# A change to a kernel

A Trainium2 kernel in raw Bass. Each change is traced through the code before it is run; then its result is given, and at the end why.

## The inputs

From the reference program:

~~~python
D_MODEL = 1024
BATCH = 1
SEQ = 2048
DEPTH = 1
DEC_BATCH = 8
DEC_SEQ = 4
PAST_LEN = 16384
PAGE_SIZE = 128
R_HEADS = 4
R_DK = 128
R_DV = 128
M_HEADS = 4
M_DK = 128
M_DV = 128
R_WIDTH = R_HEADS * R_DV
M_WIDTH = M_HEADS * M_DV
MIX_WIDTH = R_WIDTH + M_WIDTH
M_CONV = 4
FF_CONV = 3
D_FF = 2816
CHUNK = 128
ROPE_THETA = 10000.0
RMS_EPS = 1e-6
GN_EPS = 1e-5
IN_WIDTHS = (R_HEADS * R_DK, R_HEADS * R_DK, R_WIDTH, R_WIDTH,
             M_HEADS * M_DK, M_HEADS * M_DK, M_WIDTH, M_WIDTH, M_HEADS, M_HEADS)
IN_COLS = sum(IN_WIDTHS)
MCONV_CH = 2 * M_HEADS * M_DK
kernel_name = 'hymba_retnet_mlstm_convffn_adaln_step'
_drawn_inputs = setup_inputs
def setup_inputs(seed: int = 0) -> dict:
    key = jax.random.key(seed)
    ks = jax.random.split(key, 32)
    def nrm(k, shape, scale):
        return jax.random.normal(k, shape, jnp.float32) * scale
    return {
        'x_prompt': nrm(ks[0], (BATCH, SEQ, D_MODEL), 1.0),
        'x_sample': nrm(ks[1], (DEC_BATCH, DEC_SEQ, D_MODEL), 1.0),
        'c_prompt': nrm(ks[2], (BATCH, D_MODEL), 1.0),
        'c_sample': nrm(ks[3], (DEC_BATCH, D_MODEL), 1.0),
        'state_ret': nrm(ks[4], (DEPTH, DEC_BATCH, R_HEADS, R_DK, R_DV), 1.0),
        'state_mlstm_C': nrm(ks[5], (DEPTH, DEC_BATCH, M_HEADS, M_DK, M_DV), 1.0),
        'state_mlstm_n': nrm(ks[6], (DEPTH, DEC_BATCH, M_HEADS, M_DK), 0.5),
        'state_mlstm_m': nrm(ks[7], (DEPTH, DEC_BATCH, M_HEADS), 1.0),
        'state_mconv': nrm(ks[8], (DEPTH, DEC_BATCH, M_CONV - 1, MCONV_CH), 1.0),
        'state_ffconv': nrm(ks[9], (DEPTH, DEC_BATCH, FF_CONV - 1, D_FF), 1.0),
        'w_ada': nrm(ks[10], (DEPTH, D_MODEL, 6 * D_MODEL), D_MODEL ** -0.5),
        'b_ada': nrm(ks[11], (DEPTH, 6 * D_MODEL), 0.02),
        'norm1_w': 1.0 + nrm(ks[12], (DEPTH, D_MODEL), 0.02),
        'norm2_w': 1.0 + nrm(ks[13], (DEPTH, D_MODEL), 0.02),
        'w_in': nrm(ks[14], (DEPTH, D_MODEL, IN_COLS), D_MODEL ** -0.5),
        'b_igate': nrm(ks[15], (DEPTH, M_HEADS), 0.1),
        'b_fgate': jnp.linspace(3.0, 6.0, M_HEADS, dtype=jnp.float32)[None, :]
                   + nrm(ks[16], (DEPTH, M_HEADS), 0.1),
        'mconv_w': nrm(ks[17], (DEPTH, M_CONV, MCONV_CH), M_CONV ** -0.5),
        'mconv_b': nrm(ks[18], (DEPTH, MCONV_CH), 0.02),
        'ret_norm_w': 1.0 + nrm(ks[19], (DEPTH, R_WIDTH), 0.02),
        'mlstm_norm_w': 1.0 + nrm(ks[20], (DEPTH, M_WIDTH), 0.02),
        'w_out': nrm(ks[21], (DEPTH, MIX_WIDTH, D_MODEL), MIX_WIDTH ** -0.5),
        'w_up': nrm(ks[22], (DEPTH, D_MODEL, 2 * D_FF), D_MODEL ** -0.5),
        'ffconv_w': nrm(ks[23], (DEPTH, FF_CONV, D_FF), FF_CONV ** -0.5),
        'ffconv_b': nrm(ks[24], (DEPTH, D_FF), 0.02),
        'w_down': nrm(ks[25], (DEPTH, D_FF, D_MODEL), D_FF ** -0.5),
        'final_w': 1.0 + nrm(ks[26], (D_MODEL,), 0.02),
    }
def setup_inputs(seed=0):
    import zlib
    import numpy as np
    out = dict(_drawn_inputs(seed))
    spreads = {}
    factors = {'norm2_w': 3.072,
     'b_igate': 8.0,
     'ret_norm_w': 8.0,
     'mlstm_norm_w': 8.0,
     'ffconv_b': 6.871,
     'final_w': 2.748}
    for name, (base, spread) in spreads.items():
        noise = np.random.default_rng([zlib.crc32(name.encode()), seed]).standard_normal(out[name].shape)
        drawn = base * np.exp(spread * noise) if base else spread * noise
        out[name] = __import__('jax').numpy.asarray(drawn.astype(out[name].dtype))
    for name, factor in factors.items():
        out[name] = (out[name] * factor).astype(out[name].dtype)
    return out
~~~

## The kernel

This version passes the check below. Parts that the changes do not touch are left out, as marked.

~~~python
from contextlib import ExitStack
import numpy as np
import concourse.bass as bass
from concourse import mybir
ALU = mybir.AluOpType
ACT = mybir.ActivationFunctionType
AX = mybir.AxisListType
F32 = mybir.dt.float32
F16 = mybir.dt.float16
I32 = mybir.dt.int32
MAX_OVER_PARTITIONS = bass.bass_isa.ReduceOp.max
P = 128
D = 1024
KC = D // P
SEQ, CH = 2048, 128
NCH = SEQ // CH
DB, DS = 8, 4
NS = DB * DS
NT = SEQ + NS
H, HD = 4, 128
W = H * HD
NC9 = 1 + DB
# ... lines 23 to 25 left out
RMS_EPS, GN_EPS = 1e-6, 1e-5
# ... lines 27 to 31 left out
class Steps:
    def __init__(self, eng, sem, base=0):
        self.eng, self.sem, self.base, self.n = eng, sem, base, 0
    def then(self, ins):
        self.n += 1
        ins.then_inc(self.sem, 1)
        self.eng.wait_ge(self.sem, self.base + self.n)
# ... lines 39 to 62 left out
class Core:
    def __init__(self, nc, ctx, io):
        self.nc, self.ctx, self.io = nc, ctx, io
        self.ident = self.sb(ctx, "identity", [P, P])
        self.vec = self.sb(ctx, "vec", [P, V_END])
        self.vec2 = self.sb(ctx, "vec2", [P, V2_END])
        self.ab = self.sb(ctx, "ab", [P, 2, 2, KC, NC9])
        self.mscale = self.sb(ctx, "mscale", [P, 2])
        self.minv = self.sb(ctx, "minv", [P, 2])
        self.hinv = self.sb(ctx, "hinv", [P, 2])
        self.w_gate = self.sb(ctx, "w_gate", [P, 2, KC, P], F16)
        self.inv_in = self.sb(ctx, "inv_in", [P, 5])
        self.inv_mls = self.sb(ctx, "inv_mls", [P, 4])
        self.inv_out = self.sb(ctx, "inv_out", [P, 2])
        self.wp_mls = nc.dram_tensor("w_mls_parts", [4, P, 2, KC, 512], F16, kind="Internal").ap()
        self.wp_out = nc.dram_tensor("w_out_parts", [2, P, 2, KC, 512], F16, kind="Internal").ap()
        self.h1 = nc.dram_tensor("h1_parts", [NCH + 1, P, 2, KC, P], F16, kind="Internal").ap()
        self.g = nc.dram_tensor("gates_ada", [2, NC9, D], F32, kind="Internal").ap()
        self.y = nc.dram_tensor("mixed", [NT, D], F32, kind="Internal").ap()
        self.x1 = nc.dram_tensor("x_mid", [NT, D], F32, kind="Internal").ap()
        self.aT = nc.dram_tensor("act_cols", [FB, P, NT], F32, kind="Internal").ap()
    def sb(self, ctx, name, shape, dt=F32):
        return ctx.enter_context(self.nc.sbuf_tensor(name, shape, dt))
    def ps(self, ctx, name, shape):
        return ctx.enter_context(self.nc.psum_tensor(name, shape, F32))
    def sem(self, name):
        self.sems.append(self.nc.alloc_semaphore(name=name))
        return self.sems[-1]
# ... lines 91 to 99 left out
def power_of_two(nc, steps, big, scale, inverse, bits):
    steps.then(nc.vector.tensor_scalar(bits, big.bitcast(I32), 23, None, ALU.logical_shift_right))
    steps.then(nc.vector.tensor_scalar(bits, bits, 40, 230, ALU.max, ALU.min))
    steps.then(nc.vector.tensor_scalar(scale.bitcast(I32), bits, -1, 268, ALU.mult, ALU.add))
    steps.then(nc.vector.tensor_scalar(scale.bitcast(I32), scale.bitcast(I32), 23, None, ALU.logical_shift_left))
    steps.then(nc.vector.tensor_scalar(inverse.bitcast(I32), bits, -14, None, ALU.add))
    steps.then(nc.vector.tensor_scalar(inverse.bitcast(I32), inverse.bitcast(I32), 23, None, ALU.logical_shift_left))
class CutWeights:
    def __init__(self, core, ctx, name, blocks, size, inv=None):
        self.core, self.nc, self.blocks = core, core.nc, blocks
        self.raw = core.sb(ctx, f"{name}_raw", [P, 2, size])
        n = len(blocks)
        self.red = core.sb(ctx, f"{name}_red", [P, 3, n])
        self.inv = core.sb(ctx, f"{name}_inv", [P, n]) if inv is None else inv
        self.bits = core.sb(ctx, f"{name}_bits", [P, n], I32)
        self.landed = [core.sem(f"{name}_raw_in{u}") for u in range(2)]
        self.maxed, self.all_maxed = core.sem(f"{name}_maxed"), core.sem(f"{name}_all_maxed")
        self.scaled, self.hi_cut, self.lo_cut = core.sem(f"{name}_scaled"), core.sem(f"{name}_hi_cut"), core.sem(f"{name}_lo_cut")
        self.steps = core.sem(f"{name}_steps")
# ... lines 119 to 127 left out
        sp.dma_start(self.view(b), self.blocks[b][0], allow_slow_non_contiguous=True).then_inc(self.landed[b % 2], 16)
# ... lines 129 to 137 left out
        steps = Steps(dve, self.steps, 6 * b)
# ... lines 139 to 149 left out
class PrepareWeights:
    def __init__(self, core, ctx, name, src, parts, inv, raw=None):
        self.nc, self.src, self.parts, self.inv = core.nc, src, parts, inv
        self.raw = core.sb(ctx, f"{name}_raw", [P, KC, 512]) if raw is None else raw
        self.cut = core.sb(ctx, f"{name}_cut", [P, 2, KC, 512], F16)
        self.red, self.bits = core.sb(ctx, f"{name}_red", [P, 4]), core.sb(ctx, f"{name}_bits", [P, 1], I32)
        self.carrier = core.sb(ctx, f"{name}_carrier", [1, 1])
        self.landed, self.maxed, self.all_maxed = (core.sem(f"{name}_{n}") for n in ("raw_in", "maxed", "all_maxed"))
        self.scaled, self.hi_cut, self.lo_cut, self.parts_free = (core.sem(f"{name}_{n}") for n in ("scaled", "hi_cut", "lo_cut", "parts_free"))
        self.steps = core.sem(f"{name}_steps")
    def start(self, dve):
        self.nc.vector.memset(self.carrier[:], 0.0).then_inc(self.parts_free, 16)
    def load_raw(self, sp, b):
        sp.wait_ge(self.lo_cut, b)
        sp.dma_start(self.raw[:], self.src[b]).then_inc(self.landed, 16)
# ... lines 165 to 168 left out
        steps = Steps(dve, self.steps, 6 * b)
# ... lines 170 to 174 left out
    def reduce(self, pool, b):
        pool.wait_ge(self.maxed, b + 1)
        self.nc.gpsimd.tensor_tensor(self.carrier[:], self.carrier[:], self.carrier[:], ALU.add)
# ... lines 178 to 190 left out
def modulate(nc, core, which, out, src, T, steps):
    f, g = (core.ab[:, which, q, :, 1:NC9] if T == NS else core.ab[:, which, q, :, 0:1] for q in range(2))
    out, src = out[:, :, 0:T], src[:, :, 0:T]
    if T == NS:
        out, src = (a.rearrange("p k (b u) -> p k b u", u=DS) for a in (out, src))
        f, g = (a.unsqueeze(3).broadcast_to([P, KC, DB, DS]) for a in (f, g))
    else:
# ... lines 198 to 203 stand in the diff
    w = core.w_ret = core.sb(ctx, "w_ret", [P, 2, KC, 4 * W], F16)[:]
    wg = core.w_gate.rearrange("p j k (a n) -> p j k a n", a=2)[:, :, :, :, 0:H]
    win = core.io["w_in"][0].rearrange("(k p) n -> p k n", p=P)
# ... lines 207 to 212 stand in the diff
        rows = core.sb(ctx, "rows", [P, 2, P])
        crow = core.sb(ctx, "crow", [NC9, D])
        cth = core.sb(ctx, "cth", [NC9, D])
        cT = core.sb(ctx, "cT", [P, KC, NC9])
        NB, HALF = 4, 512
        wa = core.sb(ctx, "wa", [P, NB, KC, HALF])
        mrow = core.sb(ctx, "mrow", [NC9, 12, HALF])
        mod = core.sb(ctx, "mod", [P, 6, KC, NC9])
# ... lines 221 to 224 left out
        p_mod = core.ps(ctx, "p_mod", [NC9, NB, HALF])
        p_col = core.ps(ctx, "p_col", [P, 6, KC, NC9])
        small, c_in = core.sem("ada_small"), core.sem("c_in")
        wa_in, wa_used = [core.sem(f"wa_in{u}") for u in range(NB)], core.sem("wa_used")
        vecs_turned, vecs_here = core.sem("vecs_turned"), core.sem("vecs_here")
        c_tanh, c_silu, c_turned, c_here = core.sem("c_tanh"), core.sem("c_silu"), core.sem("c_turned"), core.sem("c_here")
        mod_here, mod_turned, g_out = core.sem("mod_here"), core.sem("mod_turned"), core.sem("g_out")
        dve_steps, bound_here, bound_all, gates_zero = core.sem("ada_steps"), core.sem("bound_here"), core.sem("bound_all"), core.sem("gates_zero")
# ... lines 233 to 239 left out
        def _(sp):
            sp.dma_start(crow[0:1, :], io["c_prompt"]).then_inc(c_in, 16)
            sp.dma_start(crow[1:NC9, :], io["c_sample"]).then_inc(c_in, 16)
# ... lines 243 to 245 left out
            for name, n in (("b_ada", 48), ("norm1_w", 8), ("norm2_w", 8), ("mconv_w", 32), ("mconv_b", 8)):
                src = io[name][0]
                src = src.rearrange("j (a b) -> (j a) b", b=P) if name == "mconv_w" else src.rearrange("(a b) -> a b", b=P)
                sp.dma_start(rows[at:at + n, 0, :], src).then_inc(small, 16)
                at += n
# ... lines 251 to 256 stand in the diff
                sp.dma_start(wa[:, i % NB], wada[ORDER[i]]).then_inc(wa_in[i % NB], 16)
# ... lines 258 to 264 left out
        def _(pe):
            pe.wait_ge(c_in, 16 * 3)
            pe.wait_ge(c_silu, 1)
            for k in range(KC):
                last = pe.transpose(p_c[:, k, 0:NC9], cth[:, k * P:(k + 1) * P], core.ident[0:NC9, 0:NC9])
# ... lines 270 to 285 left out
            for q in (0, 1, 3, 4):
                for k in range(KC):
                    last = pe.transpose(p_col[:, q, k, :], mrow[:, 2 * q + k // 4, (k % 4) * P:(k % 4 + 1) * P], core.ident[0:NC9, 0:NC9])
# ... lines 289 to 291 left out
        @block.scalar
# ... lines 293 to 304 stand in the diff
            nc.vector.tensor_scalar(cth[:], crow[:], 0.5, None, ALU.mult).then_inc(c_silu, 1)
            dve.wait_ge(c_turned, 1)
            nc.vector.tensor_copy(cT[:], p_c[:, :, 0:NC9]).then_inc(c_here, 1)
# ... lines 308 to 312 left out
            def add_bias(i):
                dve.wait_ge(wa_used, i + 1)
                nc.vector.tensor_tensor(mrow[:, ORDER[i]], p_mod[:, i % NB, :], mrow[:, ORDER[i]], ALU.add).then_inc(mod_here, 1)
            def factors():
# ... lines 317 to 319 left out
                for s in range(2):
                    nw = core.vec[:, (V_N1, V_N2)[s]:(V_N1, V_N2)[s] + KC].unsqueeze(2).broadcast_to([P, KC, NC9])
                    steps.then(nc.vector.scalar_tensor_tensor(out=core.ab[:, s, 0], in0=mod[:, 3 * s + 1], scalar=1.0, in1=nw, op0=ALU.add, op1=ALU.mult))
# ... lines 323 to 325 left out
                    last = nc.vector.scalar_tensor_tensor(out=red[:, s:s + 1], in0=red[:, 2:3], scalar=float(D) ** 0.5, in1=red[:, 3:4], op0=ALU.mult, op1=ALU.add)
# ... lines 327 to 338 left out
            for b in (1, 2):
                cut.find_scale(dve, b)
                add_bias(3 + 2 * b)
# ... lines 342 to 347 stand in the diff
            add_bias(10)
            add_bias(11)
        @block.gpsimd
        def _(pool):
            for b in range(4):
# ... lines 353 to 358 stand in the diff
    with ExitStack() as ctx:
        sb, ps = (lambda *a: core.sb(ctx, *a)), (lambda *a: core.ps(ctx, *a))
# ... lines 361 to 366 left out
        mask_p, mask_s = sb("rmask_pt", [P, H, P]), sb("rmask_st", [NS, H, NS])
# ... lines 368 to 376 stand in the diff
        pr, S = sb("probs_t", [P, H, P]), sb("S", [P, H, HD])
# ... lines 378 to 380 left out
        S_s = sb("S_s", [P, DB, H, HD])
# ... lines 382 to 388 stand in the diff
        block = ctx.enter_context(nc.Block())
# ... lines 390 to 396 stand in the diff
            sp.dma_start(nw[:], io["ret_norm_w"].broadcast_to([P, W])).then_inc(s["const"], 16)
            prep.load_raw(sp, 0)
            sp.dma_start(S_s[:], io["state_ret"][0].rearrange("b h d e -> d b h e")).then_inc(s["state_in"], 16)
# ... lines 400 to 423 stand in the diff
            step(1)
# ... lines 425 to 434 left out
            with sp.Fori(10, NCH - 2) as c:
# ... lines 436 to 442 stand in the diff
            save_y(NCH - 2, P)
# ... lines 444 to 453 left out
            sp.wait_ge(s["h_saved"], 16 * (NCH + 1))
# ... lines 455 to 465 stand in the diff
                    pe.wait_ge(s["h_lo"], c + 1)
# ... lines 467 to 543 left out
                        pe.matmul(out, qm[:, i, e, :], S_s[:, e, i, :], start=(e == 0), stop=False)
                    last = pe.matmul(out, pr[0:NS, i, 0:NS], v[0:NS, i, :], start=False, stop=True)
# ... lines 546 to 555 stand in the diff
                act.wait_ge(s["h_saved"], 16 * c)
                nc.scalar.copy(h[:, 0, :, 0:T], hf[:, :, 0:T]).then_inc(s["h_hi"], 1)
            def qk(c, T, qs):
                act.wait_ge(s["q_done"], c + 1)
# ... lines 560 to 562 left out
                act.wait_ge(s["k_done"], c + 1)
# ... lines 564 to 571 left out
            def copy_v(c, T):
                act.wait_ge(s["v_done"], c + 1)
                act.wait_ge(s["s_done"], c)
                nc.scalar.activation(v[0:T].rearrange("p h e -> p (h e)"), prj[0:T, 2, :], ACT.Copy, scale=ks[0:T, 2:3]).then_inc(s["v_here"], 1)
            def gate_tanh(c, T):
# ... lines 577 to 586 stand in the diff
            copy_v(0, P)
            gate_tanh(0, P)
            def step(c, T, Ta, Tn, Tnn, qs, between=None):
                qk(c, T, qs)
                copy_qkT(c - 1, Ta)
                if Tn:
                    h_hi(c + 1, Tn)
                if between:
                    between()
# ... lines 596 to 603 stand in the diff
                step(2 * b + 3, P, P, P, P, qs_p, lambda: prep.cut_hi(act, b))
            with act.Fori(10, NCH - 2) as c:
                step(c, P, P, P, P, qs_p)
            step(NCH - 2, P, P, P, NS, qs_p)
            step(NCH - 1, P, P, NS, 0, qs_p)
            step(NCH, NS, P, 0, 0, qs_s)
# ... lines 610 to 623 stand in the diff
                dve.wait_ge(s["h_hi"], c + 1)
                nc.vector.tensor_tensor(h[:, 1, :, 0:T], hf[:, :, 0:T], h[:, 0, :, 0:T], ALU.subtract).then_inc(s["h_lo"], 1)
            def rotate(c, T, steps):
                dve.wait_ge(s["qk_raw"], c + 1)
                dve.wait_ge(s["rope_in"], 16 * c + 16)
# ... lines 629 to 635 left out
                nc.vector.tensor_tensor(r4(rot)[:, :, 1], r4(rot)[:, :, 1], r4(rs)[:, :, 1], ALU.add).then_inc(s["qk_rot"], 1)
# ... lines 637 to 640 left out
            def state(c):
                dve.wait_ge(s["s_done"], c + 1)
                for i in range(H):
                    last = nc.vector.scalar_tensor_tensor(out=S[:, i, :], in0=S[:, i, :], scalar=CDEC_P[i], in1=att[:, 0, i * P:(i + 1) * P], op0=ALU.mult, op1=ALU.add)
                last.then_inc(s["state_here"], 1)
            def norm_y(c, T, steps):
# ... lines 647 to 654 left out
                nc.vector.tensor_scalar(rstd[0:T, :, 0], mv[0:T, :, 1], GN_EPS, None, ALU.add).then_inc(s["var_here"], 1)
# ... lines 656 to 663 left out
            def gate(c, T):
                dve.wait_ge(s["g_tanh"], c + 1)
# ... lines 666 to 676 stand in the diff
            dve.wait_ge(s["const"], 16 * 7)
            base.then(nc.vector.tensor_scalar(ks[:], core.inv_in[:, 1:5], core.hinv[:, 0:1], None, ALU.mult))
            base.then(nc.vector.tensor_scalar(qs_p[:], dec_p[:, 0:H], ks[:, 0:1], None, ALU.mult))
            base.then(nc.vector.tensor_scalar(qs_s[:], dec_s[:, 0:H], ks[0:NS, 0:1], None, ALU.mult))
            base.then(nc.vector.tensor_scalar(ks[:, 1:2], ks[:, 1:2], QK_SCALE, None, ALU.mult))
# ... lines 682 to 688 stand in the diff
            gate(0, P)
            def step(c, T, Ta, Tn, Tnn, steps, mask, between=None):
                rotate(c, T, steps)
                if Tn:
                    h_full(c + 1, Tn, steps)
                probs(c - 1, Ta, mask)
                if Tn:
                    h_lo(c + 1, Tn)
                state(c - 1)
# ... lines 698 to 707 stand in the diff
                steps = Steps(dve, s["steps"], base.n + (2 * b + 1) * per)
                step(2 * b + 2, P, P, P, P, steps, mask_p, lambda: prep.find_scale(dve, b))
                step(2 * b + 3, P, P, P, P, steps, mask_p, lambda: prep.cut_lo(dve, b))
            with dve.Fori(10, NCH - 2) as c:
                steps = Steps(dve, s["steps"], base.n + (c - 1) * per)
                step(c, P, P, P, P, steps, mask_p)
                assert steps.n == per
            steps = Steps(dve, s["steps"], base.n + (NCH - 3) * per)
# ... lines 716 to 729 left out
            for b in range(DB):
                dve.wait_ge(s["sb_done"], b + 1)
                bank = (att, prj)[b % 2]
                for i in range(H):
                    last = nc.vector.scalar_tensor_tensor(out=S_new[:, b, i, :], in0=S_s[:, b, i, :], scalar=CDEC_S[i], in1=bank[:, 0, i * P:(i + 1) * P], op0=ALU.mult, op1=ALU.add)
                last.then_inc(s["sb_here"], 1)
                if b + 2 < DB:
                    mask_k(b + 2)
# ... lines 738 to 747 stand in the diff
                pool.wait_ge(s["qk_rot"], c)
# ... lines 749 to 756 left out
            def head_rstd(c, T):
                pool.wait_ge(s["var_here"], c + 1)
                nc.gpsimd.tensor_tensor(rstd[0:T, :, 1], rstd[0:T, :, 0], half[0:T], ALU.pow).then_inc(s["rstd_here"], 1)
# ... lines 760 to 768 stand in the diff
            gate_weight(0, P)
            def step(c, T, Ta, Tnn, dec, between=None):
                sin_part(c, T)
                head_rstd(c - 1, Ta)
# ... lines 773 to 782 stand in the diff
                step(2 * b + 3, P, P, P, dec_p)
# ... lines 784 to 789 left out
def phase_mls(core):
    nc, io = core.nc, core.io
    with ExitStack() as ctx:
        sb, ps = (lambda *a: core.sb(ctx, *a)), (lambda *a: core.ps(ctx, *a))
        w = sb("mls_w", [P, 2, KC, 4 * W], F16)
        prep = PrepareWeights(core, ctx, "outw", io["w_out"][0].rearrange("(k p) (b n) -> b p k n", p=P, n=512), core.wp_out, core.inv_out)
        HE = HD + 1
        h = sb("m_h", [P, 2, 2, KC, P], F16)
# ... lines 798 to 800 left out
        nw, ks, half = sb("mls_nw", [P, W]), sb("mls_scales", [P, 8]), sb("m_minus_half", [P, H])
# ... lines 802 to 805 left out
        mrows = C_new[:].rearrange("p b h e -> p (b h e)")[0:DB * 3, 0:D]
# ... lines 807 to 810 left out
        IG, XF, E, LF, B, CR, MX, WM, EM, WK = range(10)
# ... lines 812 to 821 left out
        QB, KB, VB, GB = 0, 1, 1, 0
        EMT = 256
        s = {k: core.sem("m_" + k) for k in (
            "const w_in0 w_in1 w_in2 w_in3 h_in0 h_in1 mq_done mk_done v_done g_done gates_done mb_here mbt_here tap0 conv tanh2 qk_here v_here "
# ... lines 826 to 836 left out
        def _(sp):
            sp.dma_start(h[:, 0], core.h1[0]).then_inc(s["h_in0"], 16)
            sp.dma_start(w[:, :, :, 0:W], core.wp_mls[0]).then_inc(s["w_in0"], 16)
            for dst, src in ((mfar_p[:], io["mfar_p"]), (mfar_s[:], io["mfar_s"]), (seq_cols[:], io["seq_cols"]), (of_seq[:], io["of_seq"]),
# ... lines 841 to 845 left out
                sp.dma_start(dst, src, allow_slow_non_contiguous=True).then_inc(s["const"], 16)
            for q in range(1, 4):
                sp.dma_start(w[:, :, :, q * W:(q + 1) * W], core.wp_mls[q]).then_inc(s[f"w_in{q}"], 16)
            def load_h(c, buf, T):
                sp.wait_ge(s["g_done"], c - 1)
# ... lines 851 to 896 left out
        def _(pe):
# ... lines 898 to 905 left out
            def project_rows(q, c, T, buf):
# ... lines 907 to 910 left out
                last.then_inc(s[("v_done", "g_done")[q - 2]], 1)
# ... lines 912 to 953 left out
            def turn_rows():
                pe.wait_ge(s["const"], 16 * 11)
# ... lines 956 to 1021 left out
        def _(act):
            def conv_in(c, T):
                act.wait_ge(s["mbt_here"], c)
                for q in range(2):
                    act.wait_ge(s[("mq_done", "mk_done")[q]], c + 1)
                    src = of_heads(prj[:, (QB, KB)[q], :], T)
                    if T == P:
                        dst = mb[:, q * H:(q + 1) * H, 3:3 + P]
                    else:
                        dst = mbs[:, q * H:(q + 1) * H, :, 3:3 + DS]
                        src = src.rearrange("p h (b u) -> p h b u", u=DS)
                    nc.scalar.activation(dst, src, ACT.Copy, scale=ks[:, q:q + 1]).then_inc(s["mb_here"], 1)
            def first_tap(c, T):
                act.wait_ge(s["mb_here"], 2 * c + 2)
                for k in range(KC):
                    src = mb[:, k, 0:P] if T == P else mbs[:, k, :, 0:DS]
# ... lines 1038 to 1043 left out
            def copy_v(c, T):
                act.wait_ge(s["v_done"], c + 1)
                act.wait_ge(s["s_done"], c)
                nc.scalar.activation(v[0:T, :, 0:HD], of_heads(prj[0:T, VB, :], P), ACT.Copy, scale=ks[0:T, 2:3]).then_inc(s["v_here"], 1)
            def gate_tanh(c, T):
                act.wait_ge(s["g_done"], c + 1)
# ... lines 1050 to 1126 left out
        def _(dve):
# ... lines 1128 to 1146 left out
            def convolve(c, T, steps):
                dve.wait_ge(s["tap0"], c + 1)
                for j in range(1, 4):
                    for k in range(KC):
                        src = mb[:, k, j:j + P] if T == P else mbs[:, k, :, j:j + DS]
# ... lines 1152 to 1159 left out
            def silu(c, T):
                dve.wait_ge(s["tanh2"], c + 1)
                nc.vector.scalar_tensor_tensor(out=qk[:, :, 0:T], in0=th2[:, :, 0:T], scalar=1.0, in1=cv[:, :, 0:T], op0=ALU.add, op1=ALU.mult).then_inc(s["qk_here"], 1)
# ... lines 1163 to 1195 left out
            def norm_y(c, T, steps):
# ... lines 1197 to 1211 left out
                nc.vector.tensor_scalar(rr[0:T, 2, :], rr[0:T, 2, :], GN_EPS, None, ALU.add).then_inc(s["var_here"], 1)
# ... lines 1213 to 1224 left out
            def gate(c, T):
                dve.wait_ge(s["g_tanh"], c + 1)
                dve.wait_ge(s["y_here"], c)
                nc.vector.scalar_tensor_tensor(out=gt[0:T], in0=th[0:T], scalar=1.0, in1=nw[0:T], op0=ALU.add, op1=ALU.mult).then_inc(s["gate"], 1)
            base = Steps(dve, s["steps"])
# ... lines 1230 to 1232 left out
            dve.wait_ge(s["const"], 16 * 11)
# ... lines 1234 to 1266 left out
            step(1, P, P, Steps(dve, s["steps"], base.n))
            with dve.Fori(0, 2) as b:
                steps = Steps(dve, s["steps"], base.n + (4 * b + 1) * per)
# ... lines 1270 to 1274 left out
                steps = Steps(dve, s["steps"], base.n + (c - 1) * per)
                step(c, P, P, steps)
                assert steps.n == per, steps.n
            steps = Steps(dve, s["steps"], base.n + (NCH - 1) * per)
# ... lines 1279 to 1309 left out
        def _(pool):
            def head_rstd(c, T):
                pool.wait_ge(s["var_here"], c + 1)
                nc.gpsimd.tensor_tensor(rr[0:T, 3, :], rr[0:T, 2, :], half[0:T], ALU.pow).then_inc(s["rstd_here"], 1)
# ... lines 1314 to 1322 left out
def phase_out(core):
    nc, io = core.nc, core.io
    with ExitStack() as ctx:
        sb, ps = (lambda *a: core.sb(ctx, *a)), (lambda *a: core.ps(ctx, *a))
# ... lines 1327 to 1331 left out
        x, x1, xn = sb("o_x", [P, D]), sb("o_x1", [P, D]), sb("o_xn", [P, D])
        junk, st, half = sb("o_junk", [P, D], F16), sb("o_stats", [P, 4]), sb("o_minus_half", [P, 1])
        hf, h = sb("o_h_full", [P, KC, P]), core.h2
        tpy, tpx, po = ps("tpy", [P, KC, P]), ps("o_tpx", [P, KC, P]), ps("po", [P, 2, 2, 512])
        s = {k: core.sem("o_" + k) for k in (
# ... lines 1337 to 1340 left out
        x_rows = io["x_prompt"][0].rearrange("(c p) n -> c p n", p=P)
        xs = io["x_sample"].rearrange("b s n -> (b s) n")
        @block.sync
        def _(sp):
# ... lines 1345 to 1347 left out
            sp.dma_start(g_p[:], core.g[0, 0:1].broadcast_to([P, D])).then_inc(s["const"], 16)
            for u in range(DS):
                sp.dma_start(g_s[u:NS:DS, :], core.g[0, 1:NC9]).then_inc(s["const"], 16)
            sp.dma_start(x[:], x_rows[0]).then_inc(s["x_in"], 16)
# ... lines 1352 to 1354 left out
            def load_x(src, c, T):
                sp.wait_ge(s["x1_here"], c)
                sp.dma_start(x[0:T], src).then_inc(s["x_in"], 16)
# ... lines 1358 to 1380 left out
        def _(pe):
# ... lines 1382 to 1400 left out
            def turn_x(c, T):
                pe.wait_ge(s["xn_ready"], c + 1)
                pe.wait_ge(s["h_full"], c)
                for k in range(KC):
                    last = pe.transpose(tpx[:, k, 0:T], xn[0:T, k * P:(k + 1) * P], core.ident[0:T, 0:T])
                last.then_inc(s["x_turned"], 1)
# ... lines 1407 to 1429 left out
        def _(act):
# ... lines 1431 to 1439 left out
            def norm_x(c, T):
                act.wait_ge(s["x_rms"], c + 1)
                act.wait_ge(s["x_turned"], c)
                nc.scalar.activation(xn[0:T], x1[0:T], ACT.Copy, scale=st[0:T, 2:3]).then_inc(s["xn_ready"], 1)
            def square(c, T):
                act.wait_ge(s["x1_here"], c + 1)
                act.wait_ge(s["x_mean"], c)
                nc.scalar.activation(junk[0:T], x1[0:T], ACT.Square, accum_out=st[0:T, 0:1]).then_inc(s["x_sq"], 1)
            def h_hi(c, T):
                act.wait_ge(s["h_full"], c + 1)
                nc.scalar.copy(part(c, 0, T), hf[:, :, 0:T]).then_inc(s["h_hi"], 1)
# ... lines 1451 to 1481 left out
        def _(dve):
# ... lines 1483 to 1493 left out
            def residual(c, T, buf, g, steps):
                dve.wait_ge(s["prod"], c + 1)
                dve.wait_ge(s["x_in"], 16 * c + 16)
                dve.wait_ge(s["x1_saved"], 16 * c)
                dve.wait_ge(s["x_sq"], c)
                dve.wait_ge(s["xn_ready"], c)
# ... lines 1500 to 1503 left out
                nc.vector.tensor_tensor(x1[0:T], x1[0:T], x[0:T], ALU.add).then_inc(s["x1_here"], 1)
            def x_mean(c, T):
                dve.wait_ge(s["x_sq"], c + 1)
                dve.wait_ge(s["x_rms"], c)
                nc.vector.tensor_scalar(st[0:T, 1:2], st[0:T, 0:1], 1.0 / D, RMS_EPS, ALU.mult, ALU.add).then_inc(s["x_mean"], 1)
            def h_full(c, T, steps):
                dve.wait_ge(s["x_turned"], c + 1)
                dve.wait_ge(s["h_lo"], c)
                modulate(nc, core, 1, hf, tpx, T, steps).then_inc(s["h_full"], 1)
            def h_lo(c, T):
                dve.wait_ge(s["h_hi"], c + 1)
                nc.vector.tensor_tensor(part(c, 1, T), hf[:, :, 0:T], part(c, 0, T), ALU.subtract).then_inc(s["h_lo"], 1)
            base = Steps(dve, s["steps"])
            nc.vector.memset(core.up.carrier[:], 0.0)
            nc.vector.memset(half[:], -0.5).then_inc(s["half"], 1)
            find_scale(0, P, base)
            y_lo(0, P, 0)
            dve.wait_ge(s["const"], 16 * (1 + DS))
# ... lines 1522 to 1544 left out
                steps = Steps(dve, s["steps"], base.n + i * (2 * per))
# ... lines 1546 to 1551 left out
            steps = Steps(dve, s["steps"], base.n + (NCH - 4) * per)
# ... lines 1553 to 1562 left out
        def _(pool):
            def x_rms(c, T):
                pool.wait_ge(s["x_mean"], c + 1)
                pool.wait_ge(s["xn_ready"], c)
                nc.gpsimd.tensor_tensor(st[0:T, 2:3], st[0:T, 1:2], half[0:T, 0:1], ALU.pow).then_inc(s["x_rms"], 1)
            pool.wait_ge(s["half"], 1)
# ... lines 1569 to 1575 left out
class UpWeights:
    def __init__(self, core, ctx):
        self.nc, self.hinv = core.nc, core.hinv
        self.src = core.io["w_up"][0].rearrange("(k p) (v f n) -> f p k v n", p=P, v=2, n=P)
        self.raw = core.sb(ctx, "u_raw", [P, KC, 2, P])
        self.w = core.sb(ctx, "u_w", [P, 2, 2, KC, 2, P], F16)
        self.red, self.bits = core.sb(ctx, "u_red", [P, 2, 4]), core.sb(ctx, "u_bits", [P, 2], I32)
        self.kv = core.sb(ctx, "u_scale", [P, 2, 2])
        self.carrier = core.sb(ctx, "u_carrier", [1, 1])
        self.raw_in, self.maxed, self.all_maxed, self.scaled, self.hi_cut, self.lo_cut = (
            core.sem("u_" + n) for n in ("raw_in", "w_maxed", "w_all_maxed", "w_scaled", "w_hi_cut", "w_lo_cut"))
    def load_raw(self, sp, b):
        sp.wait_ge(self.lo_cut, b)
        for v in range(2):
            sp.dma_start(self.raw[:, :, v, :], self.src[b, :, :, v, :]).then_inc(self.raw_in, 16)
# ... lines 1591 to 1608 left out
    core.h2 = core.sb(ctx, "h2_parts", [P, NCH + 1, 2, KC, P], F16)
    core.up = UpWeights(core, ctx)
def phase_up(core):
    nc, io = core.nc, core.io
    with ExitStack() as ctx:
        sb, ps = (lambda *a: core.sb(ctx, *a)), (lambda *a: core.ps(ctx, *a))
# ... lines 1615 to 1625 left out
        s = {k: core.sem("u_" + k) for k in (
# ... lines 1627 to 1676 left out
        def _(pe):
# ... lines 1678 to 1682 left out
            def product(b, u, g, v):
# ... lines 1684 to 1687 left out
                last.then_inc(s[("u_done", "v_done")[v]], 1)
# ... lines 1689 to 1718 left out
        def _(act):
            def u_in(b, u, g):
                act.wait_ge(s["u_done"], 5 * b + g + 1)
                t, n = GROUPS[g]
                src = pu[:, (5 * u + g) % 2, 0:n]
                if g < 4:
                    dst = ub[:, u, 2 + t:2 + t + n]
                else:
                    dst, src = us[:, u, :, 2:2 + DS], src.rearrange("p (b u) -> p b u", u=DS)
                nc.scalar.activation(dst, src, ACT.Copy, scale=kv[:, u, 0:1]).then_inc(s["ub_here"], 1)
            def tap0(b, u, g):
# ... lines 1730 to 1732 left out
                if g < 4:
                    src, dst = ub[:, u, t:t + n], cv[:, x, 0:n]
                else:
                    act.wait_ge(s["us_here"], b + 1)
                    src, dst = us[:, u, :, 0:DS], cv[:, x, 0:n].rearrange("p (b u) -> p b u", u=DS)
# ... lines 1738 to 1769 left out
        def _(dve):
# ... lines 1771 to 1775 left out
            def convolve(b, u, g, steps):
# ... lines 1777 to 1780 left out
                for j in (1, 2):
                    if g < 4:
                        src, dst = ub[:, u, t + j:t + j + n], cv[:, x, 0:n]
                    else:
                        src, dst = us[:, u, :, j:j + DS], cv[:, x, 0:n].rearrange("p (b u) -> p b u", u=DS)
# ... lines 1786 to 1824 left out
            base = Steps(dve, s["steps"])
# ... lines 1826 to 1831 left out
                steps = Steps(dve, s["steps"], base.n + (i - 1) * per)
# ... lines 1833 to 1835 left out
            steps = Steps(dve, s["steps"], base.n + (FB // 2 - 2) * per)
# ... lines 1837 to 1851 left out
def phase_down(core):
    nc, io = core.nc, core.io
    with ExitStack() as ctx:
        sb, ps = (lambda *a: core.sb(ctx, *a)), (lambda *a: core.ps(ctx, *a))
# ... lines 1856 to 1864 left out
        junk, st, half = sb("d_junk", [P, D], F16), sb("d_stats", [P, 4]), sb("d_minus_half", [P, 1])
# ... lines 1866 to 1870 left out
        def _(sp):
# ... lines 1872 to 1878 left out
            def load_x(c, T):
                sp.wait_ge(s["out_here"], c)
                sp.dma_start(x[0:T], core.x1[bass.ds(c * P, T)]).then_inc(s["x_in"], 16)
# ... lines 1882 to 1933 left out
        def _(act):
# ... lines 1935 to 1942 left out
            def square(c, T):
                act.wait_ge(s["x2_here"], c + 1)
                act.wait_ge(s["x_mean"], c)
                nc.scalar.activation(junk[0:T], x[0:T], ACT.Square, accum_out=st[0:T, 0:1]).then_inc(s["x_sq"], 1)
# ... lines 1947 to 1978 left out
                nc.vector.tensor_scalar(st[0:T, 1:2], st[0:T, 0:1], 1.0 / D, RMS_EPS, ALU.mult, ALU.add).then_inc(s["x_mean"], 1)
                dve.wait_ge(s["x_rms"], c + 1)
                nc.vector.scalar_tensor_tensor(out=out[0:T], in0=x[0:T], scalar=st[0:T, 2:3], in1=fw[0:T], op0=ALU.mult, op1=ALU.mult).then_inc(s["out_here"], 1)
            base = Steps(dve, s["steps"])
# ... lines 1983 to 1999 left out
                steps = Steps(dve, s["steps"], base.n + 2 * i)
# ... lines 2001 to 2006 left out
            steps = Steps(dve, s["steps"], base.n + NCH - 2)
# ... lines 2008 to 2012 left out
        def _(pool):
            def x_rms(c, T):
                pool.wait_ge(s["x_mean"], c + 1)
                nc.gpsimd.tensor_tensor(st[0:T, 2:3], st[0:T, 1:2], half[0:T, 0:1], ALU.pow).then_inc(s["x_rms"], 1)
# ... lines 2017 to 2030 left out
        core = Core(nc, ctx, io)
        core.run((input_weights, phase_ada, phase_ret))
        core.run((no_shared, phase_mls), (up_shared, phase_out, phase_up), (no_shared, phase_down))
def kernel(**inputs):
# ... lines 2035 to 2037 left out
    arrays, io = {}, {}
    for name, value in [(n, inputs[n]) for n in _DATA] + list(shape_constants().items()):
        a = np.ascontiguousarray(value)
        arrays[f"in_{name}_dram"] = a
        io[name] = nc.dram_tensor(f"in_{name}_dram", a.shape, mybir.dt.from_np(a.dtype), kind="ExternalInput").ap()
    for name, shape in _OUTS.items():
        io[name] = nc.dram_tensor(f"out_{name}_dram", shape, F32, kind="ExternalOutput").ap()
# ... lines 2045 to 2047 left out
~~~

## The check

Each version is built for the chip and then run in the instruction-level simulator with its race detector on. The run must end, and the outputs must be finite and agree with the reference within bounds. A version can fail by a data race, a semaphore race, a deadlock, NaN or inf, wrong values, a read of memory that it has not written, or a refusal by the build. The simulator fills memory that was never written with NaN and refuses most reads of bytes that still belong to an earlier tile.

## Change 1, to the kernel above

~~~diff
--- before.py
+++ after.py
@@ -198,6 +198,32 @@
         f, g = (a.broadcast_to([P, KC, T]) for a in (f, g))
     steps.then(nc.vector.tensor_tensor(out, src, f, ALU.mult))
     return nc.vector.tensor_tensor(out, out, g, ALU.add)
+class InputNorm:
+    def __init__(self, core, ctx):
+        self.nc = core.nc
+        self.x, self.xn = core.sb(ctx, "x_t", [P, D]), core.sb(ctx, "xn", [P, D])
+        self.junk = core.sb(ctx, "junk", [P, D], F16)
+        self.st = core.sb(ctx, "x_stats", [P, 4])
+        self.half = core.sb(ctx, "minus_half", [P, H])
+        self.x_in, self.x_sq, self.x_mean, self.x_rms, self.ready, self.turned = (
+            core.sem("r_" + n) for n in ("x_in", "x_sq", "x_mean", "x_rms", "xn_ready", "x_turned"))
+    def load_x(self, sp, src, c, T):
+        sp.wait_ge(self.ready, c)
+        sp.dma_start(self.x[0:T, :], src).then_inc(self.x_in, 16)
+    def square(self, act, c, T):
+        act.wait_ge(self.x_in, 16 * c + 16)
+        act.wait_ge(self.x_mean, c)
+        self.nc.scalar.activation(self.junk[0:T], self.x[0:T], ACT.Square, accum_out=self.st[0:T, 0:1]).then_inc(self.x_sq, 1)
+    def norm(self, dve, c, T):
+        dve.wait_ge(self.x_sq, c + 1)
+        self.nc.vector.tensor_scalar(self.st[0:T, 1:2], self.st[0:T, 0:1], 1.0 / D, RMS_EPS, ALU.mult, ALU.add).then_inc(self.x_mean, 1)
+        dve.wait_ge(self.x_rms, c + 1)
+        dve.wait_ge(self.turned, c)
+        self.nc.vector.tensor_scalar(self.xn[0:T], self.x[0:T], self.st[0:T, 2:3], None, ALU.mult).then_inc(self.ready, 1)
+    def rms(self, pool, c, T):
+        pool.wait_ge(self.x_mean, c + 1)
+        pool.wait_ge(self.ready, c)
+        self.nc.gpsimd.tensor_tensor(self.st[0:T, 2:3], self.st[0:T, 1:2], self.half[0:T, 0:1], ALU.pow).then_inc(self.x_rms, 1)
 def no_shared(core, ctx):
     pass
 def input_weights(core, ctx):
@@ -207,6 +233,7 @@
     core.cut_in = CutWeights(core, ctx, "win", [(win[:, :, 8 * W:8 * W + 2 * H], wg[:, 0], wg[:, 1])]
                              + [(win[:, :, q * W:(q + 1) * W], w[:, 0, :, q * W:(q + 1) * W], w[:, 1, :, q * W:(q + 1) * W]) for q in range(4)],
                              KC * W, core.inv_in)
+    core.norm1 = InputNorm(core, ctx)
 def phase_ada(core):
     nc, io = core.nc, core.io
     with ExitStack() as ctx:
@@ -251,6 +278,7 @@
             sp.dma_start(rows[0:66, 1, :], io["ffconv_w"][0].rearrange("j (a b) -> (j a) b", b=P)).then_inc(small, 16)
             sp.dma_start(rows[66:88, 1, :], io["ffconv_b"][0].rearrange("(a b) -> a b", b=P)).then_inc(small, 16)
             sp.dma_start(mrow[:].rearrange("c q n -> c (q n)"), io["b_ada"].broadcast_to([NC9, 6 * D])).then_inc(small, 16)
+            core.norm1.load_x(sp, io["x_prompt"][0, 0:P], 0, P)
             for i in range(1, 12):
                 if i >= NB:
                     sp.wait_ge(wa_used, i - NB + 1)
@@ -293,12 +321,14 @@
         def _(act):
             act.wait_ge(c_in, 16 * 3)
             nc.scalar.activation(cth[:], crow[:], ACT.Tanh, scale=0.5).then_inc(c_tanh, 1)
+            core.norm1.square(act, 0, P)
             act.wait_ge(gates_zero, 1)
             for b in range(4):
                 cut.cut_hi(act, b)
         @block.vector
         def _(dve):
             steps = Steps(dve, dve_steps)
+            steps.then(nc.vector.memset(core.norm1.half[:], -0.5))
             nc.vector.memset(core.w_gate[:], 0.0).then_inc(gates_zero, 1)
             dve.wait_ge(c_tanh, 1)
             steps.then(nc.vector.scalar_tensor_tensor(out=crow[:], in0=cth[:], scalar=1.0, in1=crow[:], op0=ALU.add, op1=ALU.mult))
@@ -342,6 +372,7 @@
                 cut.cut_lo(dve, b)
                 add_bias(4 + 2 * b)
             factors()
+            core.norm1.norm(dve, 0, P)
             cut.find_scale(dve, 3)
             add_bias(9)
             cut.cut_lo(dve, 3)
@@ -353,6 +384,7 @@
                 if b == 3:
                     pool.wait_ge(bound_here, 1)
                     nc.gpsimd.partition_all_reduce(red[:, 4:6], red[:, 6:8], P, MAX_OVER_PARTITIONS).then_inc(bound_all, 1)
+                    core.norm1.rms(pool, 0, P)
                 cut.reduce(pool, b)
 def phase_ret(core):
     nc, io = core.nc, core.io
@@ -368,9 +400,7 @@
         seq_cols, of_seq = sb("seq_cols_t", [P, DB, NS]), sb("of_seq_t", [NS, DB])
         nw = sb("ret_nw", [P, W])
         qs_p, qs_s, ks = sb("q_scale_p", [P, H]), sb("q_scale_s", [NS, H]), sb("ret_scales", [P, 4])
-        x, junk, xn = sb("x_t", [P, D]), sb("junk", [P, D], F16), sb("xn", [P, D])
-        st = sb("x_stats", [P, 4])
-        half = sb("minus_half", [P, H])
+        norm, xn, half = core.norm1, core.norm1.xn, core.norm1.half
         hf, h = sb("h_full", [P, KC, P]), sb("h_parts_t", [P, 2, KC, P], F16)
         raw, rot, rs = sb("qk_raw_t", [P, 2 * H, HD]), sb("qk_rot_t", [P, 2 * H, HD]), sb("rot_sin", [P, 2 * H, HD])
         kd, v, qkT = sb("k_decayed", [P, H, HD]), sb("v_t", [P, H, HD]), sb("qkT", [P, 2 * H, P])
@@ -382,7 +412,7 @@
         qm, km = sb("q_masked", [P, H, DB, NS]), sb("k_masked", [NS, 2, H, HD])
         tpx, prj, att = ps("tpx", [P, KC, P]), ps("prj", [P, 4, 512]), ps("att", [P, 2, 512])
         s = {n: core.sem("r_" + n) for n in (
-            "const x_in x_sq x_mean x_rms xn_ready x_turned h_full h_hi h_lo h_saved rope_in q_done k_done v_done g_done "
+            "const h_full h_hi h_lo h_saved rope_in q_done k_done v_done g_done "
             "qk_raw sin_done qk_rot kd_here qk_turned qkT_here v_here scores_done probs_here o_done s_done state_here "
             "var_here rstd_here y_here y_saved g_tanh gate gw_here steps sc_here state_in "
             "qm_here km_here sb_done sb_here s_saved S_zero").split()}
@@ -390,7 +420,7 @@
         x_rows = io["x_prompt"][0].rearrange("(c p) n -> c p n", p=P)
         @block.sync
         def _(sp):
-            sp.dma_start(x[:], x_rows[0]).then_inc(s["x_in"], 16)
+            norm.load_x(sp, x_rows[1], 1, P)
             sp.dma_start(rope[:], io["rope"][0:P]).then_inc(s["rope_in"], 16)
             for dst, name in ((dec_p, "dec_p"), (dec_s, "dec_s"), (mask_p, "rmask_p"), (mask_s, "rmask_s"), (seq_cols, "seq_cols"), (of_seq, "of_seq")):
                 sp.dma_start(dst[:], io[name]).then_inc(s["const"], 16)
@@ -400,24 +430,20 @@
             def save_h(c, T):
                 sp.wait_ge(s["h_lo"], c + 1)
                 sp.dma_start(core.h1[bass.ds(c, 1)].rearrange("o p a k t -> p (o a) k t")[:, :, :, 0:T], h[:, :, :, 0:T]).then_inc(s["h_saved"], 16)
-            def load_x(src, c, T):
-                sp.wait_ge(s["xn_ready"], c)
-                sp.dma_start(x[0:T, :], src).then_inc(s["x_in"], 16)
             def load_rope(c, T, row):
                 sp.wait_ge(s["qk_rot"], c)
                 sp.dma_start(rope[0:T], io["rope"][bass.ds(row, T)]).then_inc(s["rope_in"], 16)
             def save_y(c, T):
                 sp.wait_ge(s["y_here"], c + 1)
                 sp.dma_start(core.y[bass.ds(c * P, T), 0:W], y[0:T].rearrange("p h e -> p (h e)")).then_inc(s["y_saved"], 16)
-            load_x(x_rows[1], 1, P)
             save_h(0, P)
             load_rope(1, P, P)
             save_h(1, P)
-            load_x(x_rows[2], 2, P)
+            norm.load_x(sp, x_rows[2], 2, P)
             def loads(c):
                 load_rope(c + 1, P, (c + 1) * P)
                 save_h(c + 1, P)
-                load_x(x_rows[c + 2], c + 2, P)
+                norm.load_x(sp, x_rows[c + 2], c + 2, P)
             def step(c):
                 loads(c)
                 save_y(c - 1, P)
@@ -436,7 +462,7 @@
                 step(c)
             load_rope(NCH - 1, P, (NCH - 1) * P)
             save_h(NCH - 1, P)
-            load_x(io["x_sample"].rearrange("b s n -> (b s) n"), NCH, NS)
+            norm.load_x(sp, io["x_sample"].rearrange("b s n -> (b s) n"), NCH, NS)
             save_y(NCH - 3, P)
             load_rope(NCH, NS, SEQ)
             save_h(NCH, NS)
@@ -455,11 +481,11 @@
         @block.tensor
         def _(pe):
             def turn_x(c, T):
-                pe.wait_ge(s["xn_ready"], c + 1)
+                pe.wait_ge(norm.ready, c + 1)
                 pe.wait_ge(s["h_full"], c)
                 for k in range(KC):
                     last = pe.transpose(tpx[:, k, 0:T], xn[0:T, k * P:(k + 1) * P], core.ident[0:T, 0:T])
-                last.then_inc(s["x_turned"], 1)
+                last.then_inc(norm.turned, 1)
             def project(q, c, T):
                 done = s[("q_done", "k_done", "v_done", "g_done")[q]]
                 if q == 0:
@@ -546,10 +572,6 @@
             last.then_inc(s["o_done"], 1)
         @block.scalar
         def _(act):
-            def square(c, T):
-                act.wait_ge(s["x_in"], 16 * c + 16)
-                act.wait_ge(s["x_mean"], c)
-                nc.scalar.activation(junk[0:T], x[0:T], ACT.Square, accum_out=st[0:T, 0:1]).then_inc(s["x_sq"], 1)
             def h_hi(c, T):
                 act.wait_ge(s["h_full"], c + 1)
                 act.wait_ge(s["g_done"], c)
@@ -577,10 +599,9 @@
                 act.wait_ge(s["g_done"], c + 1)
                 act.wait_ge(s["gate"], c)
                 nc.scalar.activation(th[0:T], prj[0:T, 3, :], ACT.Tanh, scale=ks[0:T, 3:4]).then_inc(s["g_tanh"], 1)
-            square(0, P)
             h_hi(0, P)
             cut.cut_hi(act, 4)
-            square(1, P)
+            norm.square(act, 1, P)
             act.wait_ge(s["sc_here"], 1)
             qk(0, P, qs_p)
             h_hi(1, P)
@@ -596,8 +617,8 @@
                 copy_v(c, T)
                 gate_tanh(c, T)
                 if Tnn:
-                    square(c + 2, Tnn)
-            square(2, P)
+                    norm.square(act, c + 2, Tnn)
+            norm.square(act, 2, P)
             step(1, P, P, P, P, qs_p)
             with act.Fori(0, 4) as b:
                 step(2 * b + 2, P, P, P, P, qs_p)
@@ -610,14 +631,8 @@
             copy_qkT(NCH, NS)
         @block.vector
         def _(dve):
-            def x_norm(c, T):
-                dve.wait_ge(s["x_sq"], c + 1)
-                nc.vector.tensor_scalar(st[0:T, 1:2], st[0:T, 0:1], 1.0 / D, RMS_EPS, ALU.mult, ALU.add).then_inc(s["x_mean"], 1)
-                dve.wait_ge(s["x_rms"], c + 1)
-                dve.wait_ge(s["x_turned"], c)
-                nc.vector.tensor_scalar(xn[0:T], x[0:T], st[0:T, 2:3], None, ALU.mult).then_inc(s["xn_ready"], 1)
             def h_full(c, T, steps):
-                dve.wait_ge(s["x_turned"], c + 1)
+                dve.wait_ge(norm.turned, c + 1)
                 dve.wait_ge(s["h_lo"], c)
                 modulate(nc, core, 0, hf, tpx, T, steps).then_inc(s["h_full"], 1)
             def h_lo(c, T):
@@ -666,11 +681,9 @@
                 dve.wait_ge(s["y_here"], c)
                 nc.vector.scalar_tensor_tensor(out=gt[0:T], in0=th[0:T], scalar=1.0, in1=prj[0:T, 3, :], op0=ALU.add, op1=ALU.mult).then_inc(s["gate"], 1)
             base = Steps(dve, s["steps"])
-            base.then(nc.vector.memset(half[:], -0.5))
             prep.start(dve)
             nc.vector.memset(S[:], 0.0).then_inc(s["S_zero"], 1)
             dve.wait_ge(s["S_zero"], 1)
-            x_norm(0, P)
             h_full(0, P, base)
             h_lo(0, P)
             cut.find_scale(dve, 4)
@@ -682,7 +695,7 @@
             base.then(nc.vector.tensor_scalar(ks[:, 3:4], ks[:, 3:4], 0.5, None, ALU.mult))
             nc.vector.tensor_scalar(nw[:], nw[:], ks[:, 3:4], None, ALU.mult).then_inc(s["sc_here"], 1)
             cut.cut_lo(dve, 4)
-            x_norm(1, P)
+            norm.norm(dve, 1, P)
             rotate(0, P, base)
             h_full(1, P, base)
             h_lo(1, P)
@@ -698,10 +711,10 @@
                 norm_y(c - 1, Ta, steps)
                 gate(c, T)
                 if Tnn:
-                    x_norm(c + 2, Tnn)
+                    norm.norm(dve, c + 2, Tnn)
                 if between:
                     between()
-            x_norm(2, P)
+            norm.norm(dve, 2, P)
             per = 1 + 1 + 3
             step(1, P, P, P, P, Steps(dve, s["steps"], base.n), mask_p)
             with dve.Fori(0, 4) as b:
@@ -738,10 +751,6 @@
             norm_y(NCH, NS, steps)
         @block.gpsimd
         def _(pool):
-            def x_rms(c, T):
-                pool.wait_ge(s["x_mean"], c + 1)
-                pool.wait_ge(s["xn_ready"], c)
-                nc.gpsimd.tensor_tensor(st[0:T, 2:3], st[0:T, 1:2], half[0:T, 0:1], ALU.pow).then_inc(s["x_rms"], 1)
             def sin_part(c, T):
                 pool.wait_ge(s["qk_raw"], c + 1)
                 pool.wait_ge(s["rope_in"], 16 * c + 16)
@@ -760,9 +769,8 @@
             def gate_weight(c, T):
                 pool.wait_ge(s["gate"], c + 1)
                 nc.gpsimd.tensor_tensor(gt[0:T], gt[0:T], nw[0:T], ALU.mult).then_inc(s["gw_here"], 1)
-            x_rms(0, P)
             cut.reduce(pool, 4)
-            x_rms(1, P)
+            norm.rms(pool, 1, P)
             pool.wait_ge(s["sc_here"], 1)
             sin_part(0, P)
             decay_k(0, P, dec_p)
@@ -773,10 +781,10 @@
                 decay_k(c, T, dec)
                 gate_weight(c, T)
                 if Tnn:
-                    x_rms(c + 2, Tnn)
+                    norm.rms(pool, c + 2, Tnn)
                 if between:
                     between()
-            x_rms(2, P)
+            norm.rms(pool, 2, P)
             step(1, P, P, P, dec_p)
             with pool.Fori(0, 4) as b:
                 step(2 * b + 2, P, P, P, dec_p, lambda: prep.reduce(pool, b))
~~~

### Trace

1. The hunks in order.
   - New class `InputNorm`: buffers `x_t`, `xn`, `junk`, `x_stats`, `minus_half`; six semaphores `r_x_in`, `r_x_sq`, `r_x_mean`, `r_x_rms`, `r_xn_ready`, `r_x_turned`; four methods.
   - `input_weights`: creates `core.norm1` after `core.cut_in`, in the context shared by `phase_ada` and `phase_ret`.
   - ada sync: `load_x` for chunk 0 after the `b_ada` load.
   - ada scalar: `square(act, 0, P)` after the tanh.
   - ada vector: `half` memset under `steps`; `norm(dve, 0, P)` between `factors()` and `find_scale(dve, 3)`.
   - ada gpsimd: `rms(pool, 0, P)` at `b == 3`.
   - ret: local buffers and six semaphore names removed; sync, tensor, scalar, vector and gpsimd uses redirected to `norm`; the chunk 0 calls and the `half` memset removed.

2. Semaphore names and values. `s` in ret loses exactly the six names that `InputNorm` allocates under the prefix `r_`, so no name is made twice. Do counts carry across the phase boundary? `core.cut_in` already spans both phases with absolute counts: `cut.cut_hi(act, b)` for 0..3 in ada and `cut.cut_hi(act, 4)` in ret, with `Steps(dve, self.steps, 6 * b)`. The body of `core.run` is left out. The new object is created by the same function in the same context, and its counts continue in the same way.

3. Chunk 0 in ada. SP: `sp.wait_ge(self.ready, c)` with c=0 holds at once; the DMA raises `x_in` to 16. ACT: `x_in` >= 16 and `x_mean` >= 0, then Square writes `junk` and `st[:,0:1]`, `x_sq`=1. DVE: `x_sq` >= 1, writes `st[:,1:2]`, `x_mean`=1. Pool: `x_mean` >= 1 and `ready` >= 0, pow into `st[:,2:3]`, `x_rms`=1. DVE: `x_rms` >= 1, `turned` >= 0, writes `xn`, `ready`=1. Each read has its writer's increment ahead of it.

4. Can these waits form a cycle in ada? Pool at b=3 waits on `bound_here`, does the all-reduce, then waits for `x_mean` >= 1. DVE raises `bound_here` inside `factors()` and then runs `norm`. Pool's `cut.reduce(pool, 3)` comes after `rms`, while DVE's `find_scale(dve, 3)` comes after `norm`. DVE stops at `x_rms` only after it raised `x_mean`, which Pool needs. ACT raises `c_tanh` before it can stop in `square`, and the DMA it needs is issued before SP reaches its first ring wait `wa_used` at i=4. No cycle appears in the printed lines.

5. Who writes `half` before Pool reads it? `steps.then(nc.vector.memset(core.norm1.half[:], -0.5))` waits for completion on DVE, and `x_mean` rises later on that queue. Pool waits for `x_mean`, so the order reaches it. The shape stays [P, H], as `head_rstd` in ret needs. The count of `dve_steps` grows by one; `Steps.then` derives its waits from its own `n`. Whether a left-out line uses a constant for that semaphore cannot be seen.

6. Ret, first trips. SP `load_x(1)` waits `ready` >= 1, which ada reached, so the DMA may overwrite `x` because `norm(0)` has completed and `square(0)` precedes it through `x_sq`. `x_in` goes to 32. ACT `square(1)` waits `x_in` >= 32 and `x_mean` >= 1. DVE `norm(1)` waits `x_sq` >= 2, `x_rms` >= 2 and `turned` >= 1. PE `turn_x(0)` waits `ready` >= 1 and raises `turned` to 1; `turn_x(1)` waits `ready` >= 2. Do two `x_in` DMAs overlap on one semaphore? `load_x(1)` waits for `ready`=1, which follows the landing of chunk 0. Closed.

7. Middle and last. In the `Fori` at c=10, `norm.square(act, 12, P)` waits 16*12+16=208 for `x_in`, and the SP load for chunk 12 waits `ready` >= 12. At the last, `load_x(..., NCH, NS)` waits `ready` >= 16 and `square(16)` waits `x_in` >= 272. Seventeen loads give 16*17=272. These are the former counts, with trip 0 moved to ada.

8. Removed `base.then(memset half)` in ret: `base.n` falls by one. Later bases are `base.n + (2 * b + 1) * per` and `base.n + (NCH - 3) * per`, so they follow. `per` is 5 and does not contain the removed step. Closed.

9. Is there room in ada? The new buffers now live there too. The largest tensors, bytes per partition (a tile with few partitions still reserves its bytes on all):
   - Core: `identity` 512; `ab` 2*2*8*9*4=1152; `w_gate` 2*8*128*2=4096. Sum 5760. `vec` and `vec2` have undisclosed widths and add more.
   - Shared before the change: `w_ret` 2*8*2048*2=65536; `win_raw` 2*4096*4=32768. Running sum 104064.
   - `InputNorm`: `x_t` 4096, `xn` 4096, `junk` 2048, `x_stats` 16, `minus_half` 16. Sum 10272, running sum 114336.
   - Ada: `rows` 2*128*4=1024; `crow` 4096; `cth` 4096; `cT` 8*9*4=288; `wa` 4*8*512*4=65536; `mrow` 12*512*4=24576; `mod` 6*8*9*4=1728. Sum 101344, running sum 215680.

10. Against the limit. The Trainium skill, page "SBUF — State Buffer", gives 224 KiB active per partition less 16 KiB for the DMA descriptor scratch, about 208 KiB usable. 215680 is about 2,800 bytes over, before `vec`, `vec2`, the small scale tensors and lines 221 to 224. Without `InputNorm` the same sum is 205408, which leaves about 7,400 for the uncounted ones, so the earlier version fits and the growth of 10272 exceeds that slack.

11. Could some of these not be live together? `core.cut_in` is used in ada (`cut.cut_hi(act, b)` for b in 0..3) and again in ret, and `w_ret` is its target; both come from `input_weights`, which takes the shared context. `wa`, `mrow`, `crow`, `cth` and `mod` are separate `core.sb` calls in one `ExitStack`, none a view. `norm1` must outlive ada, since `xn` is read by `turn_x(0)` in ret. Nothing printed lets them overlap. The ret phase itself does not grow, because its local copies were removed.

12. Operand legality: Square from fp32 SBUF to F16 with a fp32 accumulator, a DVE multiply by a `[P,1]` scalar and a Pool pow all stay in SBUF with the former shapes and engines. PSUM allocations do not change.

13. Weighing. The ordering of chunk 0 holds through `x_mean`, `x_rms` and `ready`, and the counts in ret agree. The space in ada does not close: at least 215680 bytes stand against about 212,800. That would be met at allocation, before any run, on every schedule. The remaining doubt is whether the left-out construction of the core keeps the 16 KiB scratch reserved, since 229376 bytes would hold the sum. The forecast is a refusal for lack of SBUF space.

Verdict before the run: the build refuses it (chance of passing: 21 in 100).

### Result

The version was refused by the build.

~~~text
AssertionError: ran out of SBUF while allocating tensor mrow (dt.float32[9, 12, 512]); need 24576B, have 22368B (base=206976, top=229344)
  line 2040, in program: core.run((input_weights, phase_ada, phase_ret))
  line 97, in run: phase(self)
  line 246, in phase_ada: mrow = core.sb(ctx, "mrow", [NC9, 12, HALF])
  line 85, in sb: return ctx.enter_context(self.nc.sbuf_tensor(name, shape, dt))
~~~

## Trying a fix

Steps 9 and 10 found this fault: the sum with `InputNorm`'s 10272 bytes overran ada. The message stops at `mrow`, 24576 bytes against 22368 free, so 2208 are missing, and `mod` needs 1728 more. Placing `crow` and `cth` in rows of `x` and `xn` recovers 8192.

~~~diff
--- before.py
+++ after.py
@@ -239,6 +239,6 @@
     with ExitStack() as ctx:
         rows = core.sb(ctx, "rows", [P, 2, P])
-        crow = core.sb(ctx, "crow", [NC9, D])
-        cth = core.sb(ctx, "cth", [NC9, D])
+        crow = core.norm1.x[0:NC9, :]
+        cth = core.norm1.xn[0:NC9, :]
         cT = core.sb(ctx, "cT", [P, KC, NC9])
         NB, HALF = 4, 512
@@ -279,4 +279,5 @@
             sp.dma_start(rows[66:88, 1, :], io["ffconv_b"][0].rearrange("(a b) -> a b", b=P)).then_inc(small, 16)
             sp.dma_start(mrow[:].rearrange("c q n -> c (q n)"), io["b_ada"].broadcast_to([NC9, 6 * D])).then_inc(small, 16)
+            sp.wait_ge(c_silu, 1)
             core.norm1.load_x(sp, io["x_prompt"][0, 0:P], 0, P)
             for i in range(1, 12):
~~~

Known needs of 3936 bytes leave 4256 for lines 221 to 224, likely small tensors. The `x` load waits for `c_silu`, raised by the last printed use of `crow`; DVE writes `xn` only after its `c_turned` wait, past the transposes of `cth`. No cycle shows, because ACT raises `c_tanh` before `square`. The risks are larger left-out tensors, or a left-out late use of either buffer. Chance of passing: 84 in 100.

The patched version passed the check.

The pass confirms that the 8192 bytes suffice in ada, and the detector found no race over the two views; nothing was run on a chip. The patch cures the fault. It gives up early loads: `sp.wait_ge(c_silu, 1)` holds back the chunk 0 load and, on the same queue, the `wa` loads from i=1. That load could stand later in the queue. The fit rested on a guess at lines 221 to 224, and the order of the two views on there being no later use of `crow` or `cth` in left-out lines.

## Why change 1 failed

The rule is that each new tensor must fit between base, where the space already taken ends, and top, as the message's own figures show. A tensor of few partitions reserves its bytes on all 128, and the need printed for the nine rows of `mrow` is consistent with this: it is the full 24576 bytes per partition. Before the change the input norm's buffers lived only in `phase_ret`, where `wa` and `mrow` are no longer allocated.

On a chip. The build refuses this version, so no program exists and nothing reaches a chip.

The trace in hindsight. Steps 9 to 11 hold and decided it. Step 11 is right about the tensors as allocated. It did not ask whether `crow` and `cth` could become views of the new buffers, whose first use can come after their last.

The doubt in step 13, whether the 16 KiB scratch is reserved, is largely settled. Base at `mrow` is 206976, while the trace's tensors before `mrow` give 189376. The extra 17600 would be 16384 of scratch at the bottom plus 1216 of small tensors; that split is likely, as the message does not print it.

Step 4 placed `bound_here` inside `factors()` partly from left-out lines. Steps 2 and 5 rested on the unseen `core.run` and `dve_steps` lines. The pass of the patched version supports them in the simulator.

To carry over. When a change moves a phase's buffers into a context shared with an earlier phase, add up that earlier phase's live bytes per partition, counting tiles of few partitions in full. Before adding space, look for a short-lived buffer there whose last read is already ordered before the moved buffer's first write, or can be ordered so by a wait.
